# A change to a kernel

A Trainium2 kernel in raw Bass. Each change is traced through the code before it is run; then its result is given, and at the end why.

## The inputs

From the reference program:

~~~python
D_MODEL = 1024
BATCH = 1
SEQ = 512
DEPTH = 1
N_META = 16
BLOCK = 128
N_PAD = BLOCK - N_META
EPS = 1e-6
N_BRANCH = 4
SB_DIM = 64
SB_HEADS = D_MODEL // 128
SB_W = SB_HEADS * SB_DIM
RET_QK = 64
RET_V = 128
RET_HEADS = D_MODEL // 256
RET_QK_W = RET_HEADS * RET_QK
RET_V_W = RET_HEADS * RET_V
RW_DIM = 64
RW_HEADS = D_MODEL // 128
RW_W = RW_HEADS * RW_DIM
RW_W_LORA = 64
RW_A_LORA = 64
RW_V_LORA = 32
RW_G_LORA = 128
RW_IN = 3 * RW_W + RW_W_LORA + RW_A_LORA + RW_G_LORA
RW_LN_EPS = 64e-5
SW_DIM = 64
SW_QH = D_MODEL // 128
SW_KVH = SW_QH // 4
SW_G = SW_QH // SW_KVH
SW_Q_W = SW_QH * SW_DIM
SW_KV_W = SW_KVH * SW_DIM
WINDOW = 128
D_FF = 4 * D_MODEL
IN_SIZES = (SB_W, SB_W, SB_W,
            RET_QK_W, RET_QK_W, RET_V_W, RET_V_W,
            RW_IN,
            SW_Q_W, SW_KV_W, SW_KV_W,
            N_BRANCH * D_MODEL)
N_IN = 3 * SB_W + 2 * RET_QK_W + 2 * RET_V_W + RW_IN + SW_Q_W + 2 * SW_KV_W + N_BRANCH * D_MODEL
def setup_inputs(seed: int = 0) -> dict:
    key = jax.random.key(seed)
    keys = list(jax.random.split(key, 40))
    f32 = jnp.float32
    D = D_MODEL
    def nrm(shape, scale):
        return jax.random.normal(keys.pop(), shape, f32) * scale
    def gain(shape):
        return 1.0 + nrm(shape, 0.05)
    return {
        'x': nrm((BATCH, SEQ, D), 1.0),
        'meta': nrm((N_META, D), 1.0),
        'norm1_g': gain((DEPTH, D)),
        'w_in': nrm((DEPTH, D, N_IN), D ** -0.5),
        'rw_mu': jax.random.uniform(keys.pop(), (DEPTH, RW_IN), f32),
        'rw_w0': jax.random.uniform(keys.pop(), (DEPTH, RW_W), f32, -6.0, -1.0),
        'rw_w2': nrm((DEPTH, RW_W_LORA, RW_W), 0.5 * RW_W_LORA ** -0.5),
        'rw_a0': nrm((DEPTH, RW_W), 0.5),
        'rw_a2': nrm((DEPTH, RW_A_LORA, RW_W), 0.5 * RW_A_LORA ** -0.5),
        'rw_g2': nrm((DEPTH, RW_G_LORA, RW_W), RW_G_LORA ** -0.5),
        'rw_kk': 1.0 + nrm((DEPTH, RW_W), 0.1),
        'rw_ka': 1.0 + nrm((DEPTH, RW_W), 0.1),
        'rw_rk': nrm((DEPTH, RW_HEADS, RW_DIM), 0.1),
        'rw_ln_g': gain((DEPTH, RW_W)),
        'rw_ln_b': nrm((DEPTH, RW_W), 0.02),
        'rw_v0': nrm((DEPTH - 1, RW_W), 0.5),
        'rw_v1': nrm((DEPTH - 1, D, RW_V_LORA), D ** -0.5),
        'rw_v2': nrm((DEPTH - 1, RW_V_LORA, RW_W), 0.5 * RW_V_LORA ** -0.5),
        'sw_qn_g': gain((DEPTH, SW_DIM)),
        'sw_kn_g': gain((DEPTH, SW_DIM)),
        'sw_sink': nrm((DEPTH, SW_QH), 0.5),
        'p_sb': nrm((DEPTH, SB_W, D), SB_W ** -0.5),
        'p_ret': nrm((DEPTH, RET_V_W, D), RET_V_W ** -0.5),
        'p_rw': nrm((DEPTH, RW_W, D), RW_W ** -0.5),
        'p_sw': nrm((DEPTH, SW_Q_W, D), SW_Q_W ** -0.5),
        'w_o': nrm((DEPTH, D, D), D ** -0.5),
        'norm2_g': gain((DEPTH, D)),
        'w_up': nrm((DEPTH, D, D_FF), D ** -0.5),
        'w_down': nrm((DEPTH, D_FF, D), 0.5 * D_FF ** -0.5),
    }
def setup_inputs(seed=0):
    import zlib
    import numpy as np
    out = dict(_drawn_inputs(seed))
    spreads = {}
    factors = {'rw_w2': 8.0,
     'rw_kk': 2.827,
     'rw_ln_g': 4.39,
     'rw_ln_b': 8.0,
     'sw_qn_g': 8.0,
     'sw_kn_g': 8.0,
     'sw_sink': 8.0,
     'norm2_g': 2.855}
    for name, (base, spread) in spreads.items():
        noise = np.random.default_rng([zlib.crc32(name.encode()), seed]).standard_normal(out[name].shape)
        drawn = base * np.exp(spread * noise) if base else spread * noise
        out[name] = __import__('jax').numpy.asarray(drawn.astype(out[name].dtype))
    for name, factor in factors.items():
        out[name] = (out[name] * factor).astype(out[name].dtype)
    return out
~~~

## The kernel

This version passes the check below. Parts that the changes do not touch are left out, as marked.

~~~python
from contextlib import ExitStack
import numpy as np
import concourse.bass as bass
from concourse import mybir
ALU = mybir.AluOpType
ACT = mybir.ActivationFunctionType
AX = mybir.AxisListType
F32 = mybir.dt.float32
F32R = mybir.dt.float32r
P = 128
D = 1024
KD = D // P
T = 512
NB = T // P
N_META = 16
MB = 32
L = MB + T
# ... lines 18 to 21 left out
HD = 64
SBH = 8
RWH = 8
RETH = 4
SWH = 8
CH = 64
# ... lines 28 to 165 left out
def build(nc, x, meta, weights, lora, consts, params, out):
    with ExitStack() as ctx:
        cursor = [SBUF_BASE]
        def place(name, shape, dt=F32, at=None):
            size = 4 * int(np.prod(shape[1:]))
            size = (size + 31) // 32 * 32
            if at is None:
                at = cursor
            t = nc.alloc_sbuf_tensor_at(name, shape, dt, offset=at[0])
            at[0] += size
            assert at[0] <= SBUF_END, (name, at[0])
            return t
# ... lines 178 to 189 left out
        at = [region]
# ... lines 191 to 195 left out
        at = [region]
# ... lines 197 to 199 left out
        KR = place("rw_kappa_r", [P, 4, 2, L], at=at)
# ... lines 201 to 212 left out
        at = [mix_at]
        KT = place("rw_k_tok", [P, T], at=at)
        BT = place("rw_b_tok", [P, T], at=at)
        VT = place("rw_v_tok", [P, T], at=at)
        FK = place("rw_wz", [P, RWH, 2, HD], at=at)
        AM = place("rw_scores", [P, RWH, 4, CH], at=at)
        XX = place("rw_x", [P, RWH, CH], at=at)
# ... lines 220 to 228 stand in the diff
        post = {k: place("rwp_" + k, [P, T], at=at) for k in ("sq", "rs", "bon")}
        top = SBUF_END - 4 * (2 * T + KD * T + KD * T + 2 * 4 * T)
        at = [top]
        gtmp = place("gtmp", [P, 2, T], at=at)
# ... lines 233 to 239 left out
        at = [sb_at]
# ... lines 241 to 250 left out
        at = [top - 4 * (2 * T + 2 * L + T) - 32]
# ... lines 252 to 258 left out
        at = [region]
# ... lines 260 to 270 left out
        at = [region]
        dsc = place("sw_scores", [P, 2, 4, MB + 2 * P], at=at)
        dpm = place("sw_probs_meta", [P, 2, 4, MB], at=at)
        dpt = place("sw_probs_t", [P, 2, 2, T], at=at)
        dpmt = place("sw_probs_meta_t", [P, 2, P], at=at)
        dvmd = place("sw_vmd", [P, 2, 4, HD], at=at)
        dst_ = place("sw_stats", [P, 2, 5, 4], at=at)
        ysw = place("sw_y", [P, 4, T // 2], at=at)
        at = [max(at[0], ret_end)]
        dq = place("sw_q", [P, 4, T], at=at)
        dk = place("sw_k", [P, L], at=at)
        dv = place("sw_v", [P, NB, P], at=at)
# ... lines 283 to 289 left out
        at = [region]
# ... lines 291 to 297 left out
        pst = ctx.enter_context(nc.psum_tensor("pst", [P, 8, 512], F32))
        def scratch(name, shape):
            return nc.dram_tensor("wait_" + name, shape, F32).ap()
        spill = {"rgate": scratch("gate", (P, KD, T)), "bq": scratch("ret_q", (P, 2, T)),
# ... lines 302 to 304 left out
                 "dv": scratch("sw_v", (P, NB, P)), "dvm": scratch("sw_vm", (MB, P))}
        def sem(name):
            return ctx.enter_context(nc.semaphore(name))
# ... lines 308 to 314 left out
        dve_step, act_step, pool_step = sem("dve_step"), sem("act_step"), sem("pool_step")
        rs_ready = sem("rs_ready")
        hn_ready = sem("hn_ready")
        ht_done = sem("ht_done")
# ... lines 319 to 325 stand in the diff
        kkr_ready, kksq_ready, kksum_done, kkclamped, rn_ready = (
            sem("kkr_ready"), sem("kksq_ready"), sem("kksum_done"), sem("kkclamped"), sem("rn_ready"))
        lg_ready, e_ready, rw_elem = sem("lg_ready"), sem("e_ready"), sem("rw_elem")
        tok_done, tok_act, tok_dve = sem("tok_done"), sem("tok_act"), sem("tok_dve")
        am_done, am_ready = sem("am_done"), sem("am_ready")
        m_ready = [sem("m_ready0"), sem("m_ready1")]
        c1_done = [sem("c1_done0"), sem("c1_done1")]
        c1_copied = [sem("c1_copied0"), sem("c1_copied1")]
        tu_done = [sem("tu_done0"), sem("tu_done1")]
# ... lines 335 to 341 stand in the diff
        yf_ready, yh_ready, yl_ready = sem("yf_ready"), sem("yh_ready"), sem("yl_ready")
        merged_ready = sem("merged_ready")
        spill_copied = sem("spill_copied")
        spill_out = [sem("spill_out0"), sem("spill_out1")]
# ... lines 346 to 374 left out
        def C(name, lo=0, hi=None, rows=P):
            a, n = CONST_AT[name]
            return cst[0:rows, a + lo:a + (n if hi is None else hi)]
        def PAR(name, t):
            a, _ = PARAM_AT[name]
            return par[:, a + t:a + t + 1]
        ident = C("ident")
        headsum = C("headsum")
# ... lines 383 to 385 left out
        def four(row):
            return row.rearrange("p (h d) -> p h d", h=4)
# ... lines 388 to 500 left out
        def _(sp):
            for b in range(NB):
                if b == NB - 1:
                    sp.wait_ge(zeros_ready, 1)
# ... lines 505 to 522 left out
        def _(pool):
            nc.gpsimd.memset(xm[:], 0.0).then_inc(zeros_ready, 1)
# ... lines 525 to 554 left out
            def sw_values():
                pool.wait_ge(yl_ready, 12)
                pool.wait_ge(rsz_zeroed, 1)
                nc.gpsimd.memset(dvmd[:], 0.0).then_inc(pool_step, 1)
                pool.wait_ge(pool_step, 2)
                for kv in range(2):
                    for j in range(4):
                        pool.dma_start(dvmd[MB * j:MB * j + MB, kv, j, :], spill["dvm"][:, HD * kv:HD * kv + HD])\
# ... lines 563 to 567 left out
            def pieces(k):
                for _ in range(k):
                    n, part, parts = PIECES[piece[0]]
                    if part == parts - 1:
                        low(UNIT_NO[units_of(JOBS[n])[0]] + W_SLOTS)
                    piece[0] += 1
            def jobs(k):
                n = PIECES[piece[0]][0]
# ... lines 576 to 583 stand in the diff
                step = level0[b] + l
                for g in range(2):
                    if l == 0:
                        pool.wait_ge(am_ready, 4 * b + 2 * g + 2)
                    if step >= 2:
                        pool.wait_ge(x_ready[g], step - 1)
                    nc.gpsimd.tensor_tensor(
                        MM[0:n, step % 2, 4 * g:4 * g + 4, 0:m], AM[0:n, 4 * g:4 * g + 4, 2, 0:m],
                        C("levels", CH * l, CH * l + m, n).unsqueeze(1).broadcast_to([n, 4, m]),
# ... lines 593 to 608 left out
        def _(act):
            steps = [0]
            def link(ins):
                ins.then_inc(act_step, 1)
                steps[0] += 1
                act.wait_ge(act_step, steps[0])
            units = [0]
            def high(upto_unit):
                while units[0] < min(upto_unit, NU):
# ... lines 618 to 621 left out
                    nc.scalar.activation(w_hi[:, u % W_SLOTS, :], raw[:, u % RAW_SLOTS, :], ACT.Copy)\
# ... lines 623 to 628 left out
            for b in list(range(NB - 1)) + [NB, NB - 1]:
                r, src = (P, xt[:, b, :]) if b < NB else (MB, xm[:])
                act.wait_ge(xb_in[b] if b < NB else x_in, 16)
                link(A(sq0[0:r], src, ACT.Square, accum_out=ss0[0:r, b:b + 1]))
                link(A(rs0[0:r, b:b + 1], ss0[0:r, b:b + 1], ACT.Ln, scale=1.0 / D, bias=EPS))
                A(rs0[0:r, b:b + 1], rs0[0:r, b:b + 1], ACT.Exp, scale=-0.5).then_inc(rs_ready, 1)
            act.wait_ge(const_in, 32)
            for k in range(KD):
                act.wait_ge(ht_done, k + 1)
                A(h_hi[:, k, MB:L], pst[:, 2 + k % 4, :], ACT.Copy, scale=PAR("norm1_g", k)).then_inc(hhi_ready, 1)
                A(h_hi[:, k, 0:MB], pst[:, 6 + k % 2, 0:MB], ACT.Copy, scale=PAR("norm1_g", k)).then_inc(hhi_ready, 1)
# ... lines 640 to 643 left out
            act.wait_ge(cbuf_zeroed, 1)
            def c_copy(i):
# ... lines 646 to 649 left out
                A(halves(cbuf[:, i % 3, 1:L + 1]), pair(job_slot(n)), ACT.Copy).then_inc(c_copied, 1)
# ... lines 651 to 691 left out
            def spill_job(n):
# ... lines 693 to 697 left out
                func, scale, rows, to = ACT.Copy, 1.0, P, spill[kind]
                if kind == "bk" or kind == "dk":
                    src, n_ = pair(s), L
                    buf_in = halves(buf)
                    dst = to[:, a, :] if kind == "bk" else to
                else:
                    n_ = T
                    if kind == "rgate":
                        func, scale, dst = ACT.Tanh, 0.5, to[:, b, :]
                    elif kind in ("bv", "dv"):
                        n_ = 2 * P if kind == "bv" else P
                        cols = slice(n_ * a, n_ * a + n_)
                        if b:
                            dst = to[:, b - 1, cols]
                        else:
                            rows, dst = MB, spill[kind + "m"][:, cols]
                    else:
                        dst = to[:, a, :]
# ... lines 716 to 719 left out
                act.dma_start(dst, buf[0:rows, 0:n_]).then_inc(spill_out[i % 2], 16)
# ... lines 721 to 734 left out
            def job(n):
# ... lines 736 to 743 left out
                if kind == "aq":
                    A(sb_q[:, a, :], one, ACT.Copy, scale=float(HD) ** -0.5).then_inc(job_out[kind], 1)
                elif kind == "ak":
                    A(halves(sb_k[:, a, :]), two, ACT.Copy).then_inc(job_out[kind], 1)
                elif kind == "gate":
                    i = kind_no(n)
                    act.wait_ge(job_out["proj"], i + 1)
                    A(gate_t[:, b, :], one, ACT.Copy).then_inc(job_out[kind], 1)
# ... lines 752 to 792 left out
            def sb_end(grp):
                for t in (2 * grp, 2 * grp + 1):
# ... lines 795 to 798 left out
                    A(y_hi[:, t, :], pst[:, 1 + 2 * (t % 2), :], ACT.Copy).then_inc(yh_ready, 1)
# ... lines 800 to 804 left out
            def ret_out(b):
                if b:
                    act.wait_ge(ro_done, b)
                    A(ro[:, :, P * (b - 1):P * b], pst[:, 7 if b % 2 else 1, :].rearrange("p (h i) -> p h i", h=RETH),
                      ACT.Copy).then_inc(ro_ready, 1)
# ... lines 810 to 814 left out
            def ret_norm(h):
# ... lines 816 to 822 left out
                A(y_hi[:, h, :], ro[:, h, :], ACT.Copy).then_inc(yh_ready, 1)
# ... lines 824 to 839 left out
            def sw_keys():
                act.wait_ge(dn_ready, 1)
                act.wait_ge(ro_done, NB)
                for kv in range(2):
                    own, other = slice(HD * kv, HD * kv + HD), slice(HD - HD * kv, P - HD * kv)
                    act.dma_start(dk2[other, kv, :], dk[own, :]).then_inc(dk2_in, 16)
# ... lines 846 to 855 left out
            def sw_turn(i):
                act.wait_ge(dpt_done, i + 1)
                A(dpt[:, i % 2, 0, :], pst[:, 1, :], ACT.Copy).then_inc(dpt_act, 1)
            def sw_out(i):
                b, kv = i // 2, i % 2
                act.wait_ge(do_done, i + 1)
                o = pst[:, 6, P:3 * P].rearrange("p (t q) -> p t q", t=2)
                if i < YSW_STEPS:
                    A(ysw[:, 2 * kv:2 * kv + 2, P * b:P * b + P], o, ACT.Copy).then_inc(ysw_ready, 1)
# ... lines 865 to 868 left out
                A(y_hi[:, 2 * kv:2 * kv + 2, P * b:P * b + P], o, ACT.Copy).then_inc(yh_ready, 1)
                if i == YSW_STEPS:
                    act.wait_ge(ysw_ready, YSW_STEPS)
                    A(y_hi[:, :, 0:P * b], ysw[:], ACT.Copy).then_inc(yh_ready, 1)
# ... lines 873 to 875 left out
            def merge_tile(k):
# ... lines 877 to 879 left out
                A(h_hi[:, k, 0:T], merged[:, k, :], ACT.Copy, scale=0.5).then_inc(m_hi, 1)
            def norm2(b):
# ... lines 882 to 884 left out
                link(A(h2n[:, b, :], x2[:, b, :], ACT.Square, accum_out=ss2[:, 0, b:b + 1]))
                link(A(ss2[:, 1, b:b + 1], ss2[:, 0, b:b + 1], ACT.Ln, scale=1.0 / D, bias=EPS))
                A(ss2[:, 1, b:b + 1], ss2[:, 1, b:b + 1], ACT.Exp, scale=-0.5).then_inc(rs2_ready, 1)
            def norm2_turn(b):
                for k in range(KD):
                    if k % 4 == 0:
                        act.wait_ge(h2t_done, 2 * b + k // 4 + 1)
                    A(h_hi[:, k, P * b:P * b + P], norm2_psum(b, k), ACT.Copy, scale=PAR("norm2_g", k))\
                        .then_inc(h2hi_ready, 1)
            nc.scalar.preload_act_table_set("exp_and_others")
            for b, (n, c0) in enumerate(rw_blocks):
                m = chunks_of(b)[0][2]
                act.wait_ge(tok_done, 4 * b + 1)
                A(FK[0:n, :, 0, :], pst[0:n, 4, :].rearrange("p (h d) -> p h d", h=RWH), ACT.Copy).then_inc(tok_act, 1)
                act.wait_ge(tok_done, 4 * b + 2)
                A(VT[0:n, :], pst[0:n, 5, :], ACT.Copy).then_inc(tok_act, 1)
                fill = RW_FILL[b]
                pieces(fill["score"])
                for l in range(levels_of[b]):
                    for g in range(2 if l else 0):
                        act.wait_ge(c1_done[g], level0[b] + l + 1)
                        A(C1[0:n, 4 * g:4 * g + 4, 0:m], four(pst[0:n, 4 + 2 * g, 0:256])[:, :, 0:m], ACT.Copy)\
                            .then_inc(c1_copied[g], 1)
                    pieces(fill["c1"][l] + fill["tu"][l])
                for g in range(2):
                    act.wait_ge(f_done, 2 * b + g + 1)
                    A(FK[0:n, 4 * g:4 * g + 4, 1, :], four(pst[0:n, 4 + 2 * g, 0:256]), ACT.Copy).then_inc(f_copied, 1)
# ... lines 912 to 927 stand in the diff
            nc.scalar.preload_act_table_set("natural_log_exp_and_others")
            def post_square(t):
                act.wait_ge(postc_ready, t + 1)
                A(post["sq"][:], KR[:, t, 0, MB:L], ACT.Square).then_inc(postq_ready, 1)
            post_square(0)
            for t in range(4):
                act.wait_ge(postv_done, t + 1)
                link(A(post["rs"][:], pst[:, 7 - 4 * (t % 2), :], ACT.Ln, scale=1.0 / HD, bias=RW_LN_EPS))
# ... lines 936 to 940 left out
                A(y_hi[:, t, :], KR[:, t, 0, MB:L], ACT.Copy).then_inc(yh_ready, 1)
# ... lines 942 to 947 left out
        def _(dve):
            steps = [0]
            def link(ins):
                ins.then_inc(dve_step, 1)
                steps[0] += 1
                dve.wait_ge(dve_step, steps[0])
            V = nc.vector
            for i, b in enumerate(list(range(NB - 1)) + [NB, NB - 1]):
# ... lines 956 to 959 left out
            a, _ = PARAM_AT["rw_w0"]
            V.tensor_scalar(half_wa[:], par[:, a:a + 8], 0.5, None, ALU.mult).then_inc(par_ready, 1)
            a, _ = PARAM_AT["rw_ka"]
            V.tensor_scalar(one_minus_ka[:], par[:, a:a + 4], -1.0, 1.0, ALU.mult, ALU.add).then_inc(par_ready, 1)
# ... lines 964 to 973 left out
            V.memset(cbuf[:, :, 0:1], 0.0).then_inc(cbuf_zeroed, 1)
            def c_mix(i, dst):
                dve.wait_ge(c_copied, i + 1)
                cur = cbuf[:, i % 3, 1:L + 1]
                link(V.tensor_tensor(cdif[:], cbuf[:, i % 3, 0:L], cur, ALU.subtract))
                V.scalar_tensor_tensor(out=dst, in0=cdif[:], scalar=PAR("rw_mu", PHASE_C[i][1]), in1=cur,
                                       op0=ALU.mult, op1=ALU.add).then_inc(c_mixed, 1)
# ... lines 981 to 984 left out
            V.tensor_scalar(SG[:], SG[:], 1.0, 0.5, ALU.add, ALU.mult).then_inc(sg_ready, 1)
            for t in range(4):
                LAM, AA, LG, LGX, KKR, T1, SQ, RN, BB, E1, E2, E3 = (tt[k][:] for k in tmp_names)
                kt, rt = KH[:, t, :], KR[:, t, 1, :]
# ... lines 989 to 1026 left out
            def job(n):
# ... lines 1028 to 1039 left out
                elif kind == "proj":
# ... lines 1041 to 1044 left out
                    if a == br_order[0]:
                        V.scalar_tensor_tensor(out=merged[:, b, :], in0=gate_t[:, b, :], scalar=1.0, in1=one,
                                               op0=ALU.add, op1=ALU.mult).then_inc(job_out[kind], 1)
                    else:
                        V.scalar_tensor_tensor(out=gtmp[:, b % 2, :], in0=gate_t[:, b, :], scalar=1.0, in1=one,
                                               op0=ALU.add, op1=ALU.mult).then_inc(job_out[kind], 1)
# ... lines 1051 to 1053 left out
                elif kind == "wo":
                    dve.wait_ge(x2_in, 16)
                    dst = x2[:, b, 2 * P * a:2 * P * a + 2 * P]
                    V.tensor_tensor(dst, pst[:, 2 * s, 0:2 * P], dst, ALU.add).then_inc(job_out[kind], 1)
# ... lines 1058 to 1064 left out
                elif kind == "down":
                    c, kk = b
                    if kk == FH // 2 - 1:
                        dve.wait_ge(dense_done, n + 1)
                        for blk in range(NB):
                            dst = x2[:, blk, T * c:T * c + T]
# ... lines 1071 to 1079 left out
            def sb_meta(grp):
                dve.wait_ge(zm_ln, grp + 1)
                V.scalar_tensor_tensor(out=sb_sm[:], in0=pst[:, 7, :], scalar=0.0, in1=sb_em[:], op0=ALU.max,
                                       op1=ALU.add).then_inc(zm_sp, 1)
            def sb_z(h):
# ... lines 1085 to 1087 left out
                V.scalar_tensor_tensor(out=halves(sb_s[:, T:SB_N]), in0=pst[:, 5:7, 0:3 * P], scalar=0.0,
                                       in1=halves(sb_e[h % 2][:, T:SB_N]), op0=ALU.max, op1=ALU.add).then_inc(z_sp, 1)
            def sb_sums(h):
# ... lines 1091 to 1098 left out
                V.tensor_tensor(sb_cs[:, P:T], sb_s[:, P:T], sb_cs[:, c1:c2], ALU.add).then_inc(z_cs, 1)
# ... lines 1100 to 1113 left out
            def ret_scores(b):
# ... lines 1115 to 1119 left out
                if b:
                    dve.wait_ge(rs_done, b)
                    m = C("ret_mask").rearrange("p (h i) -> p h i", h=RETH)
                    for par_ in range(2):
                        V.tensor_tensor(rsc[:, par_:RETH:2, :], pst[:, 5 + par_, 0:2 * P].rearrange("p (h i) -> p h i", h=2),
                                        m[:, par_:RETH:2, :], ALU.mult).then_inc(rsc_ready, 1)
            def ret_out(b):
                if b < NB:
# ... lines 1128 to 1132 left out
                    for h in range(RETH):
                        r = slice(HD * (h % 2), HD * (h % 2) + HD)
                        V.scalar_tensor_tensor(out=rsz[r, h, :], in0=rsz[r, h, :], scalar=RET_CHUNK_DECAY[h],
                                               in1=pst[r, 4, 2 * P + P * (h // 2):3 * P + P * (h // 2)],
                                               op0=ALU.mult, op1=ALU.add).then_inc(rstate, 1)
# ... lines 1138 to 1152 left out
            def sw_keys():
                dve.wait_ge(dn_ready, 1)
                dve.wait_ge(ro_done, NB)
                for kv in range(2):
                    own = slice(HD * kv, HD * kv + HD)
                    V.tensor_copy(dk2[own, kv, :], dk[own, :]).then_inc(dk2_own, 1)
            def sw_scores(i):
                b, kv = i // 2, i % 2
# ... lines 1161 to 1180 left out
                V.tensor_tensor(st[:, 2, :], st[:, 0, :], sink, ALU.add).then_inc(dmx_ready, 1)
# ... lines 1182 to 1191 left out
            def sw_turn(i):
# ... lines 1193 to 1195 left out
                V.tensor_copy(dpmt[:, i % 2, :], pst[:, 7, P:2 * P]).then_inc(dpt_dve, 1)
            def sw_out(i):
                b, kv = i // 2, i % 2
                if i < YSW_STEPS:
                    return
                ts, cols = slice(2 * kv, 2 * kv + 2), slice(P * b, P * b + P)
                dve.wait_ge(yh_ready, y_count(BRANCH_SW) + i - YSW_STEPS + (1 if i == YSW_STEPS else 2))
                V.tensor_tensor(y_lo[:, ts, cols], pst[:, 6, P:3 * P].rearrange("p (t q) -> p t q", t=2),
                                y_hi[:, ts, cols].bitcast(F32), ALU.subtract)\
# ... lines 1205 to 1224 left out
            for b, (n, c0) in enumerate(rw_blocks):
# ... lines 1226 to 1230 left out
                for g in range(2):
                    for par_ in range(2):
                        dve.wait_ge(am_done, 4 * b + 2 * g + par_ + 1)
                        V.tensor_tensor(
                            AM[0:n, 4 * g + par_:4 * g + 4:2, :, 0:m],
                            pst[0:n, 4 + 2 * g + par_, :].rearrange("p (h q c) -> p h q c", h=2, q=4)[:, :, :, 0:m],
                            four(C("rw_mask", rows=n))[:, :, 0:m].unsqueeze(1).broadcast_to([n, 2, 4, m]),
                            ALU.mult).then_inc(am_ready, 1)
                idb = C("ident_chunk", 0, m, n).unsqueeze(1).broadcast_to([n, 4, m])
                for l in range(levels_of[b]):
                    for g in range(2):
                        hs = slice(4 * g, 4 * g + 4)
                        step = level0[b] + l
                        if l == 0:
                            dve.wait_ge(m_ready[g], step + 1)
                            V.tensor_tensor(XX[0:n, hs, 0:m], MM[0:n, step % 2, hs, 0:m], idb, ALU.add)
                            dve.wait_ge(c1_done[g], step + 1)
                            V.tensor_tensor(TT[0:n, hs, 0:m], four(pst[0:n, 4 + 2 * g, 0:256])[:, :, 0:m],
                                            idb, ALU.add).then_inc(x_ready[g], 1)
# ... lines 1250 to 1252 left out
                        if l < levels_of[b] - 1:
                            V.tensor_tensor(TT[0:n, hs, 0:m], TT[0:n, hs, 0:m],
                                            four(pst[0:n, 4 + 2 * g, 256:512])[:, :, 0:m], ALU.add)
                        V.tensor_tensor(XX[0:n, hs, 0:m], XX[0:n, hs, 0:m],
                                        four(pst[0:n, 5 + 2 * g, 0:256])[:, :, 0:m], ALU.add).then_inc(x_ready[g], 1)
                        dve.wait_ge(x_ready[g], step + 1)
                for g in range(2):
                    dve.wait_ge(wz_done, 2 * b + g + 1)
                    V.tensor_copy(FK[0:n, 4 * g:4 * g + 4, :, :],
                                  pst[0:n, 5 + 2 * g, :].rearrange("p (h a d) -> p h a d", h=4, a=2)).then_inc(wz_ready, 1)
                for g in range(2):
                    ts = slice(2 * g, 2 * g + 2)
                    for ci, (_, col, _) in enumerate(chunks_of(b)):
                        c = 2 * b - 1 + ci if b else 0
                        bank = 4 + 2 * g + ci
                        dve.wait_ge(mn_done, 2 + 4 * (b - 1) + 2 * g + ci + 1 if b else g + 1)
# ... lines 1269 to 1298 stand in the diff
                V.scalar_tensor_tensor(out=KR[:, t, 0, MB:L], in0=pst[:, 4 - 3 * (t % 2), :], scalar=-1.0 / HD,
                                       in1=KR[:, t, 0, MB:L], op0=ALU.mult, op1=ALU.add).then_inc(postc_ready, 1)
            post_center(0)
            for t in range(4):
                y = KR[:, t, 0, MB:L]
# ... lines 1304 to 1308 left out
                link(V.tensor_tensor(y, y, post["rs"][:], ALU.mult))
                link(V.tensor_scalar(y, y, PAR("rw_ln_g", t), PAR("rw_ln_b", t), ALU.mult, ALU.add))
                link(V.tensor_tensor(y, y, post["bon"][:], ALU.add))
# ... lines 1312 to 1324 left out
        def _(pe):
# ... lines 1326 to 1328 left out
            def product3(out, terms, first=True, final=True):
                for i, ((lh, ll), (rh, rl)) in enumerate(terms):
# ... lines 1331 to 1340 left out
            def feature_job(job, cols, part=0, parts=1):
# ... lines 1342 to 1344 left out
                for i, (c0, c1) in enumerate(cols):
# ... lines 1346 to 1481 left out
            SB_AT = [(4, 0), (5, 0), (6, 0), (6, 2 * P)]
            def sb_z(h):
# ... lines 1484 to 1486 left out
                for kb in range(NB):
                    bank, c = SB_AT[kb]
# ... lines 1489 to 1491 left out
            def sb_arg(h):
                pe.wait_ge(z_cs, h + 1)
                for kb in range(NB):
                    bank, c = SB_AT[kb]
# ... lines 1496 to 1498 left out
                    if kb < 3:
                        rhs = (sb_s if kb == 2 else sb_cs)[:, SB_COL[kb + 1]:SB_COL[kb + 1] + w - P]
                        last = M(pst[:, bank, c + P:c + w], C("neg_ones"), rhs, start=False, stop=True,
                                 skip_group_check=True)
# ... lines 1503 to 1508 left out
                last = M(pst[:, 7, :], C("carry_meta", o, o + P), sb_cs[:, 0:T], start=False, stop=True,
                         skip_group_check=True)
                if j == 3:
                    last.then_inc(zm_arg, 1)
            def sb_o(h):
# ... lines 1514 to 1520 left out
                bank = 1 + 2 * (t % 2)
# ... lines 1522 to 1574 left out
            def ret_sum(h):
                pe.wait_ge(rsq_ready, h + 1)
                M(pst[:, 4 + h % 2, :], C("neg_ones"), rsq[:, h % 2, :], start=True, stop=True).then_inc(rss_done, 1)
            def sw_sum(i):
# ... lines 1579 to 1582 left out
                else:
                    for hf in range(2):
                        last = M(pst[:, 1 + 2 * hf, 0:HL], headsum, dsq[:, 0, HL * hf:HL * hf + HL],
                                 start=True, stop=True)
                last.then_inc(dss_done, 1)
            def sw_scores(i):
                b, kv = i // 2, i % 2
# ... lines 1590 to 1597 left out
                for j in range(4):
                    h = 4 * kv + j
                    r = slice(HD * (h % 2), HD * (h % 2) + HD)
                    o = 2 * P * (j // 2)
                    M(pst[:, 4 + j % 2, o:o + w], dq[r, h // 2, P * b:P * b + P],
                      dk2[r, kv, MB + P * (b + 1) - w:MB + P * (b + 1)], start=True, stop=True)
                if i >= 2:
                    pe.wait_ge(ysw_ready, i - 1)
                for j in range(4):
                    h = 4 * kv + j
                    r = slice(HD * (h % 2), HD * (h % 2) + HD)
                    last = M(pst[:, 6 + j % 2, MB * (j // 2):MB * (j // 2) + MB], dq[r, h // 2, P * b:P * b + P],
                             dk2[r, kv, 0:MB], start=True, stop=True)
                last.then_inc(ds_done, 1)
            def sw_turn(i):
                b = i // 2
                pe.wait_ge(dp_ready, i + 1)
                own = MB + (P if b else 0)
# ... lines 1616 to 1618 left out
                for j in range(4):
                    p_ = dsc[:, i % 2, j, :]
                    c = slice(P * j, P * j + P)
                    nc.tensor.transpose(pst[:, 1, c], p_[:, own:own + P], ident)
# ... lines 1623 to 1626 left out
            def sw_out(i):
                b, kv = i // 2, i % 2
                pe.wait_ge(dpt_act, i + 1)
                pe.wait_ge(dpt_dve, i + 1)
                if i == 0:
                    pe.wait_ge(sw_in, 48)
                    pe.wait_ge(sw_vmd_ready, 16 * 8)
# ... lines 1634 to 1648 stand in the diff
                pe.wait_ge(h2n_ready, b + 1)
                if b >= 2:
                    pe.wait_ge(h2lo_ready, KD * (b - 1))
                for k in range(KD):
                    last = nc.tensor.transpose(norm2_psum(b, k), h2n[:, b, P * k:P * k + P], ident)
# ... lines 1654 to 1657 left out
            for b, (n, c0) in enumerate(rw_blocks):
                toks = slice(c0, c0 + n)
                chunks = chunks_of(b)
                m = chunks[0][2]
                for q, tile in enumerate((lambda t: KR[:, t, 0, toks], lambda t: RV[:, t, toks],
                                          lambda t: KH[:, t, toks], lambda t: BH[:, t, toks])):
                    if b >= 1:
                        pe.wait_ge(mn_ready, 1 + 4 * (b - 1))
                        pe.wait_ge(q_ready, min(2 * b - 1, NCHUNK - 1))
# ... lines 1667 to 1674 left out
                for g in range(2):
                    for ab, keys in ((0, KH), (1, BH)):
                        for t in (2 * g, 2 * g + 1):
                            for par_ in range(2):
                                r = slice(HD * par_, HD * par_ + HD)
                                o = 256 * (t % 2) + 128 * ab
                                for rows, col, _ in chunks:
                                    last = M(pst[rows, 4 + 2 * g + par_, o:o + 128]
                                             .rearrange("p (a c) -> p a c", a=2)[:, :, 0:m],
                                             keys[r, t, col:col + m], KR[r, t, :, col:col + m], start=True, stop=True)
# ... lines 1685 to 1688 left out
                for l in range(levels_of[b]):
                    step = level0[b] + l
                    for g in range(2):
# ... lines 1692 to 1694 left out
                        for h in range(4 * g, 4 * g + 4):
                            o = CH * (h % 4)
                            for rows, _, _ in chunks:
                                last = M(pst[rows, 4 + 2 * g, o:o + m], MM[rows, step % 2, h, 0:m],
                                         TT[rows, h, 0:m] if l else C("ident_chunk", 0, m)[rows],
# ... lines 1700 to 1702 left out
                    for g in range(2 if l else 0):
                        pe.wait_ge(c1_copied[g], step - b)
                        for h in range(4 * g, 4 * g + 4):
                            o = CH * (h % 4)
                            if l < levels_of[b] - 1:
                                for rows, _, _ in chunks:
                                    M(pst[rows, 4 + 2 * g, 256 + o:256 + o + m], XX[rows, h, 0:m], C1[rows, h, 0:m],
                                      start=True, stop=True)
                        for h in range(4 * g, 4 * g + 4):
                            o = CH * (h % 4)
                            for rows, _, _ in chunks:
                                last = M(pst[rows, 5 + 2 * g, o:o + m], C1[rows, h, 0:m], XX[rows, h, 0:m],
# ... lines 1715 to 1717 left out
                for g in range(2):
                    pe.wait_ge(x_ready[g], level0[b] + levels_of[b])
                    for h in range(4 * g, 4 * g + 4):
                        for rows, _, _ in chunks:
                            last = M(pst[rows, 4 + 2 * g, HD * (h % 4):HD * (h % 4) + HD], AM[rows, h, 0, 0:m],
                                     VT[rows, HD * h:HD * h + HD], start=True, stop=True)
                    last.then_inc(f_done, 1)
                pieces(fill["f"])
                for g in range(2):
                    pe.wait_ge(f_copied, 2 * b + g + 1)
                    for h in range(4 * g, 4 * g + 4):
                        for rows, _, _ in chunks:
                            last = M(pst[rows, 5 + 2 * g, P * (h % 4):P * (h % 4) + P].rearrange("p (a d) -> p a d", a=2),
                                     XX[rows, h, 0:m], FK[rows, h, :, :], start=True, stop=True)
                    last.then_inc(wz_done, 1)
# ... lines 1733 to 1776 stand in the diff
            def post_sum(t):
                M(pst[:, 4 - 3 * (t % 2), :], headsum, KR[:, t, 0, MB:L], start=True, stop=True).then_inc(post_done, 1)
            post_sum(0)
            for t in range(4):
# ... lines 1781 to 1794 left out
def host_layout(inp):
# ... lines 1796 to 1799 left out
    for name, n in PARAMS:
# ... lines 1801 to 1803 left out
        elif name == "sink":
            cols.append(np.broadcast_to(f(inp["sw_sink"])[0][None, :], (P, SWH)))
# ... lines 1806 to 1821 left out
~~~

## The check

Each version is built for the chip and then run in the instruction-level simulator with its race detector on. The run must end, and the outputs must be finite and agree with the reference within bounds. A version can fail by a data race, a semaphore race, a deadlock, NaN or inf, wrong values, a read of memory that it has not written, or a refusal by the build. The simulator fills memory that was never written with NaN and refuses most reads of bytes that still belong to an earlier tile. The race detector takes semaphore waits and drains, with what follows from them, as order. Queue order serves between TensorE's matmuls and transposes, except in the row-tile case below; on another engine it does not order a compute instruction's write after an earlier compute instruction's read, whatever the distance. It also counts as data races, when nothing orders them, two engines on one PSUM bank and 32-partition quadrant, reads included; two matmuls from different row tiles of one tiling mode into one bank and quadrant; and two Pool instructions in which different Q7 cores both read or both write the same 16 partitions, the cores being counted from each operand's start partition. A wait on an engine's compute instruction covers its earlier compute instructions. Most reads of SBUF or PSUM bytes last written under another tensor's name are refused, padding included.

## Change 1, to the kernel above

~~~diff
--- before.py
+++ after.py
@@ -220,9 +220,8 @@
         TT = place("rw_t", [P, RWH, CH], at=at)
         C1 = place("rw_c1", [P, RWH, CH], at=at)
         MM = place("rw_m", [P, 2, RWH, CH], at=at)
-        MD = place("rw_md", [P, 2, 4, P], at=at)
-        QD = place("rw_qd", [P, 2, 4, P], at=at)
-        QQ = place("rw_q", [P, 4, HD], at=at)
+        MD = place("rw_md", [P, 2, 4, HD], at=at)
+        QQ = place("rw_q", [P, 2, 4, HD], at=at)
         NG = place("rw_ng", [P, 2, 4, HD], at=at)
         stage = place("stage", [P, 2, L], at=at)
         at = [mix_at]
@@ -319,7 +318,7 @@
         hhi_ready = sem("hhi_ready")
         hlo_ready = sem("hlo_ready")
         par_ready = sem("par_ready")
-        zeros_ready, cbuf_zeroed, diag_zeroed = sem("zeros_ready"), sem("cbuf_zeroed"), sem("diag_zeroed")
+        zeros_ready, cbuf_zeroed = sem("zeros_ready"), sem("cbuf_zeroed")
         c_copied, c_mixed = sem("c_copied"), sem("c_mixed")
         wa_tanh, sg_tanh, sg_ready = sem("wa_tanh"), sem("sg_tanh"), sem("sg_ready")
         lora_done, lora_act = sem("lora_done"), sem("lora_act")
@@ -335,7 +334,7 @@
         x_ready = [sem("x_ready0"), sem("x_ready1")]
         f_done, f_copied, wz_done, wz_ready = sem("f_done"), sem("f_copied"), sem("wz_done"), sem("wz_ready")
         mn_done, mn_ready = sem("mn_done"), sem("mn_ready")
-        qn_done, q_ready, qd_ready = sem("qn_done"), sem("q_ready"), sem("qd_ready")
+        qn_done, q_ready = sem("qn_done"), sem("q_ready")
         yy_done, yy_copied = sem("yy_done"), sem("yy_copied")
         post_done, postc_ready, postq_ready, postv_done, postr_ready = (
             sem("post_done"), sem("postc_ready"), sem("postq_ready"), sem("postv_done"), sem("postr_ready"))
@@ -576,8 +575,6 @@
                 pieces(FIRST_PIECE.get(n + k, len(PIECES)) - FIRST_PIECE[n])
             low(UNIT_NO[units_of(PHASE_C[-1])[0]] + W_SLOTS)
             pool.wait_ge(rw_elem, 4)
-            nc.gpsimd.memset(MD[:], 0.0).then_inc(diag_zeroed, 1)
-            nc.gpsimd.memset(QD[:], 0.0).then_inc(diag_zeroed, 1)
             pool.wait_ge(table_in, 32)
             def level_mask(b, l):
                 n, m = rw_blocks[b][0], chunks_of(b)[0][2]
@@ -912,16 +909,6 @@
                 pieces(fill["f"] + fill["wz"] + fill["mn"] + fill["end"])
                 if b == 0:
                     continue
-                for ci in range(2):
-                    c = 2 * b - 1 + ci
-                    act.wait_ge(q_ready, c)
-                    if b == 1 and ci == 0:
-                        act.wait_ge(diag_zeroed, 2)
-                    if b >= 2:
-                        act.wait_ge(yy_done, 2 * (b - 1))
-                    for hf in range(2):
-                        r = slice(HD * hf, HD * hf + HD)
-                        A(QD[r, ci, :, HD * hf:HD * hf + HD], QQ[r, :, :], ACT.Copy).then_inc(qd_ready, 1)
                 for ci, (_, col, _) in enumerate(chunks_of(b)):
                     act.wait_ge(yy_done, 2 * (b - 1) + ci + 1)
                     A(KR[:, :, 0, col:col + CH], four(pst[:, 6 + ci, 0:256]), ACT.Copy).then_inc(yy_copied, 1)
@@ -1269,30 +1256,26 @@
                         gcb = GC[:, ts, c:c + 1].broadcast_to([P, 2, HD])
                         nps = pst[:, bank, 256:384].rearrange("p (h d) -> p h d", h=2)
                         if b == 0:
-                            V.tensor_tensor(QQ[:, ts, :], nps, gcb, ALU.mult).then_inc(q_ready if g else mn_ready, 1)
+                            V.tensor_tensor(QQ[:, 1, ts, :], nps, gcb, ALU.mult).then_inc(q_ready if g else mn_ready, 1)
                             continue
                         rr = KR[:, ts, 1, col:col + CH]
                         V.tensor_tensor(rr, rr, pst[:, bank, 0:128].rearrange("p (h d) -> p h d", h=2), ALU.add)
-                        for hf in range(2):
-                            r = slice(HD * hf, HD * hf + HD)
-                            V.tensor_tensor(MD[r, ci, ts, HD * hf:HD * hf + HD],
-                                            pst[r, bank, 128:256].rearrange("p (h d) -> p h d", h=2),
-                                            C("ident_chunk")[r].unsqueeze(1).broadcast_to([HD, 2, HD]), ALU.add)
+                        V.tensor_tensor(MD[:, ci, ts, :], pst[:, bank, 128:256].rearrange("p (h d) -> p h d", h=2),
+                                        C("ident_chunk").unsqueeze(1).broadcast_to([P, 2, HD]), ALU.add)
                         V.tensor_tensor(NG[:, ci, ts, :], nps, gcb, ALU.mult).then_inc(mn_ready, 1)
                 if b == 0:
                     dve.wait_ge(q_ready, 1)
-                    dve.wait_ge(diag_zeroed, 2)
                     continue
                 for ci in range(2):
                     c = 2 * b - 1 + ci
                     if c == NCHUNK - 1:
                         continue
+                    nxt = QQ[:, (c + 1) % 2]
                     dve.wait_ge(qn_done, c)
-                    dve.wait_ge(qd_ready, 2 * c)
                     dve.wait_ge(mn_ready, 1 + 4 * b)
-                    link(V.tensor_tensor(QQ[:], four(pst[:, 4 + ci, 0:256]),
+                    link(V.tensor_tensor(nxt, four(pst[:, 4 + ci, 0:256]),
                                          GC[:, :, c:c + 1].broadcast_to([P, 4, HD]), ALU.mult))
-                    V.tensor_tensor(QQ[:], QQ[:], NG[:, ci], ALU.add).then_inc(q_ready, 1)
+                    V.tensor_tensor(nxt, nxt, NG[:, ci], ALU.add).then_inc(q_ready, 1)
                     dve.wait_ge(q_ready, c + 1)
             def post_center(t):
                 dve.wait_ge(post_done, 3 * t + 1)
@@ -1634,15 +1617,17 @@
                 else:
                     pe.wait_ge(ysw_ready, i)
                 vc = slice(HD * kv, HD * kv + HD)
+                o = [pst[HD * par_:HD * par_ + HD, 6, P:3 * P].rearrange("p (t q) -> p t q", t=2) for par_ in range(2)]
+                def pick(which, par_):
+                    return dpt[:, i % 2, which, :].rearrange("p (t s q) -> p s t q", t=2, s=2)[:, par_]
                 for par_ in range(2):
-                    o = pst[HD * par_:HD * par_ + HD, 6, P:3 * P].rearrange("p (t q) -> p t q", t=2)
-                    def pick(which):
-                        return dpt[:, i % 2, which, :].rearrange("p (t s q) -> p s t q", t=2, s=2)[:, par_]
-                    M(o, dv[:, b, vc], pick(0), start=True, stop=True)
-                    if b:
-                        M(o, dv[:, b - 1, vc], pick(1), start=False, stop=True, skip_group_check=True)
-                    for t in range(2):
-                        last = M(o[:, t], dvmd[:, kv, 2 * t + par_, :], dpmt[:, i % 2, :], start=False, stop=True,
+                    M(o[par_], dv[:, b, vc], pick(0, par_), start=True, stop=True)
+                if b:
+                    for par_ in range(2):
+                        M(o[par_], dv[:, b - 1, vc], pick(1, par_), start=False, stop=True, skip_group_check=True)
+                for t in range(2):
+                    for par_ in range(2):
+                        last = M(o[par_][:, t], dvmd[:, kv, 2 * t + par_, :], dpmt[:, i % 2, :], start=False, stop=True,
                                  skip_group_check=True)
                 last.then_inc(do_done, 1)
             def norm2_turn(b):
@@ -1733,44 +1718,58 @@
                 pieces(fill["wz"])
                 for g in range(2):
                     pe.wait_ge(wz_ready, 2 * b + g + 1)
-                    for ci, (rows, _, _) in enumerate(chunks):
-                        bank = 4 + 2 * g + ci
-                        for h in range(4 * g, 4 * g + 4):
-                            out_rows = slice(HD * (h % 2), HD * (h % 2) + HD)
-                            cc = HD * (h // 2 % 2)
-                            hc = slice(HD * h, HD * h + HD)
-                            if b:
+                    for t in (2 * g, 2 * g + 1):
+                        cc = HD * (t % 2)
+                        quarters = [(4 + 2 * g + ci, rows, slice(HD * par_, HD * par_ + HD), 2 * t + par_,
+                                     slice(HD * (2 * t + par_), HD * (2 * t + par_) + HD))
+                                    for ci, (rows, _, _) in enumerate(chunks) for par_ in range(2)]
+                        if b:
+                            for bank, rows, out_rows, h, hc in quarters:
                                 M(pst[out_rows, bank, cc:cc + CH], FK[rows, h, 0, :], AM[rows, h, 3, :],
                                   start=True, stop=True)
+                            for bank, rows, out_rows, h, hc in quarters:
                                 M(pst[out_rows, bank, 128 + cc:128 + cc + HD], FK[rows, h, 0, :], BT[rows, hc],
                                   start=True, stop=True)
+                        for bank, rows, out_rows, h, hc in quarters:
                             M(pst[out_rows, bank, 256 + cc:256 + cc + HD], KT[rows, hc], VT[rows, hc],
                               start=True, stop=False)
+                        for bank, rows, out_rows, h, hc in quarters:
                             last = M(pst[out_rows, bank, 256 + cc:256 + cc + HD], BT[rows, hc], FK[rows, h, 1, :],
                                      start=False, stop=True)
-                        last.then_inc(mn_done, 1)
+                            if t % 2 and h % 2:
+                                last.then_inc(mn_done, 1)
                     pieces(fill["end" if g else "mn"])
                 if b == 0:
                     continue
                 pe.wait_ge(mn_ready, 1 + 4 * b)
-                for ci, (rows, _, _) in enumerate(chunks):
-                    for h in range(RWH):
-                        dst = pst[HD * (h % 2):HD * (h % 2) + HD, 6 + ci, CH * (h // 2):CH * (h // 2) + CH]
-                        M(dst, VT[rows, HD * h:HD * h + HD], AM[rows, h, 1, :], start=(h < 2), stop=True,
-                          skip_group_check=True)
-                        M(dst, FK[rows, h, 1, :], AM[rows, h, 3, :], start=False, stop=True, skip_group_check=True)
                 for ci, (_, col, _) in enumerate(chunks):
                     c = 2 * b - 1 + ci
                     pe.wait_ge(q_ready, c)
                     if c < NCHUNK - 1:
                         for t in range(4):
-                            last = M(pst[:, 4 + ci, HD * t:HD * t + HD], MD[:, ci, t, :], QQ[:, t, :],
-                                     start=True, stop=True)
+                            for par_ in range(2):
+                                r = slice(HD * par_, HD * par_ + HD)
+                                last = M(pst[r, 4 + ci, HD * t:HD * t + HD], MD[r, ci, t, :], QQ[r, c % 2, t, :],
+                                         start=True, stop=True)
                         last.then_inc(qn_done, 1)
-                    pe.wait_ge(qd_ready, 2 * c)
+                    if ci == 0:
+                        for t in range(4):
+                            for own in range(2):
+                                for cj, (rows, _, _) in enumerate(chunks):
+                                    for par_ in range(2):
+                                        h = 2 * t + par_
+                                        dst = pst[HD * par_:HD * par_ + HD, 6 + cj, CH * t:CH * t + CH]
+                                        if own:
+                                            M(dst, FK[rows, h, 1, :], AM[rows, h, 3, :], start=False, stop=True,
+                                              skip_group_check=True)
+                                        else:
+                                            M(dst, VT[rows, HD * h:HD * h + HD], AM[rows, h, 1, :], start=(t == 0),
+                                              stop=True, skip_group_check=True)
                     for t in range(4):
-                        last = M(pst[:, 6 + ci, CH * t:CH * t + CH], QD[:, ci, t, :], KR[:, t, 1, col:col + CH],
-                                 start=False, stop=True, skip_group_check=True)
+                        for par_ in range(2):
+                            r = slice(HD * par_, HD * par_ + HD)
+                            last = M(pst[r, 6 + ci, CH * t:CH * t + CH], QQ[r, c % 2, t, :], KR[r, t, 1, col:col + CH],
+                                     start=False, stop=True, skip_group_check=True)
                     last.then_inc(yy_done, 1)
             pe.wait_ge(yy_copied, 2 * NB)
             pe.wait_ge(sg_ready, 1)
~~~

### Trace

1. Hunks in order.
 - Placement: MD shrinks to [P,2,4,HD], QD goes, QQ becomes [P,2,4,HD].
 - Semaphores `diag_zeroed` and `qd_ready` go.
 - Pool: the two memsets of MD and QD go.
 - Act: the QQ to QD copies go, with waits on `q_ready`, `diag_zeroed`, `yy_done`.
 - DVE: MD is written full height without a diagonal; QQ is double-buffered by c % 2; the waits on `diag_zeroed` and `qd_ready` go.
 - PE `sw_out`: matmul order changes in bank 6.
 - PE mn section: order over (ci, par_) quarters, banks 4 to 7, `mn_done`.
 - PE state section: 64-row matmuls for qn (bank 4+ci) and yy (bank 6+ci); the score-times-value products move after the first qn.

2. Space. Bytes per partition: MD falls from 4096 to 2048, QD gives back 2048, QQ grows from 1024 to 2048. The total falls by 3072 bytes, so no limit is approached.

3. First writers. Does MD still need zeros? The qn matmul reads `MD[r, ci, t, :]`, HD columns wide, and DVE writes `MD[:, ci, ts, :]` for both g and all 128 partitions, with `mn_ready` 1+4b awaited before qn. All bytes read are written. QQ slot 1 is written at b == 0 for ts 0:2 and 2:4; c = 1 reads `QQ[r, c % 2]`, slot 1, after `q_ready` 1, which follows both writes on DVE. The DVE wait on `q_ready` 1 also stands. `ident_chunk` on all rows was read earlier as two halves, so the same bytes are used.

4. QQ reuse. At c, DVE writes slot (c+1)%2, last read by the yy matmuls of c-1. DVE first waits `qn_done` c, whose increment is on a PE matmul issued after yy of c-1, and a wait covers the earlier instructions of that engine. c = 1 writes slot 0, with no earlier reader; c = 2 writes slot 1 after qn 2, which follows yy 1. The in-place addition of NG has a `link` in between. That slot is safe without `qd_ready`.

5. Semaphore counts. `qn_done` reaches c after chunk c; the last chunk has neither a qn nor a DVE update. `mn_done`: within each g, the increments occur at t = 2g+1, h odd, once per ci, ci 0 first. That is 1 per g at b = 0 (one chunk) and 2 per g afterwards, matching `2 + 4 * (b - 1) + 2 * g + ci + 1`. `yy_done` is one per chunk as before. No cycle: qn c needs `q_ready` c, which needs qn c-1.

6. The mn section. Bank 4+2g+ci takes only operands on `rows` of chunk ci, so each bank sees a single row tile while its quarters alternate. Accumulation: for a given t, KT·VT starts in each of the (bank, half) pairs, and BT·FK accumulates next with no start to that bank and half in between. The bit clearing by a start is per bank and written quadrants in the Trainium skill's PSUM page, so par_ 0 and 1 are independent. DVE may read the ci = 0 bank when its increment arrives; the remaining quarter is for the other bank. Fine.

7. `sw_out`. dv, dpt, dvmd and dpmt are used over all 128 partitions, so no row tiles differ. Starts are at partitions 0:64 and 64:128 of bank 6, disjoint quadrants, and the accumulations follow in queue order. `pick` now takes par_ explicitly. No fault.

8. qn. `M(pst[r, 4 + ci, ...], MD[r, ci, t, :], QQ[r, c % 2, t, :])`: row tile 0 writes partitions 0:64, row tile 64 writes 64:128. Distinct quadrants. Earlier writes to bank 4+ci by mn came from row tile ci into both halves, but `pe.wait_ge(mn_ready, 1 + 4 * b)` follows DVE's reads after `mn_done`, so they are ordered by semaphores.

9. yy, with b = 1, ci = 0, c = 1. After qn, the ci == 0 block writes, for cj = 0, rows of chunk 0. The lines of `chunks_of` are not printed, but `pst[rows, ...]` with n = 128 and CH = 64 has the two chunks at partitions 0:64 and 64:128. `dst = pst[HD * par_:..., 6 + cj, ...]`, so the (cj = 0, par_ = 1) matmuls read FK and AM, or VT and AM, on partitions 0:64 (row tile 0) and write partitions 64:128 of bank 6.

10. Next comes `M(pst[r, 6 + ci, ...], QQ[r, c % 2, t, :], KR[r, t, 1, ...], start=False ...)`. With ci = 0, par_ = 1, the operands are on partitions 64:128 (row tile 64), and the output is again partitions 64:128 of bank 6. Both kinds of matmul have 64 rows and 64 output columns of the array, hence one tiling mode. Is anything between them? The last row-tile-0 write to that half is t = 3, own = 1, cj = 0, par_ = 1; after it come two cj = 1 matmuls, QQ t = 0 par_ = 0, and then the QQ t = 0 par_ = 1 matmul. No `pe.wait_ge` stands between. The only wait, `q_ready` c, precedes the block. Queue order does not serve across row tiles, and the Trainium skill's PSUM page says different row tiles may not access one bank at once and software must synchronise them.

11. Could the old code have had the same pair? The removed yy matmul took `QD[:, ci, t, :]`, all 128 rows, with a zero-padded diagonal. That is a different tiling mode, so queue order sufficed. Elsewhere the kernel keeps to one row tile per bank and quadrant, for example `4 + 2 * g + par_` with `keys[r, ...]` in the scores.

12. ci = 1, c = 2. Bank 7 has row tile 64 (cj = 1) writing partitions 0:64 with par_ = 0, then QQ row tile 0 writing the same half. Between them is `pe.wait_ge(q_ready, 2)`, met by DVE after `qn_done` 1, and that qn precedes the moved block on PE. So it does not cover the products, and this pair is unordered too, as in every later block.

13. Other yy points. Starts at t == 0, own = 0 clear bank 6+cj and its half before anything accumulates there; later t overwrite clear columns. Act's copy of bank 6 waits `yy_done` while PE has moved to banks 5 and 7. These hold.

14. Weighing. Buffers, counts and values check out. The pair of step 10 is unordered on every schedule from the first full block: two row tiles of one tiling mode writing one PSUM bank and quadrant, which the race detector reports. The forecast is a data race, first in bank 6 at b = 1.

Verdict before the run: it fails with a data race (chance of passing: 7 in 100).

### Result

The version failed with a data race.

~~~text
PsumBankConflict: PSUM bank conflict (core 0): PE WRITE(pst) and the earlier PE WRITE(pst) both use PSUM bank 6, partitions 64-95, and nothing orders them: the earlier instruction is PE instruction #1678 and engine PE is only synchronized with PE instructions through #1616. PSUM collision: two Tensor Engine matmuls from different row tiles (stationary operands at SBUF partitions 0 and 64, tiling mode 64x64) write the same PSUM bank quadrant (partitions 64-127 and 64-127) without ordering. The PE array runs different row tiles of one tiling mode concurrently; on trn2 this is NRT error 1004 (PSUM_COLLISION) at 4 or more fp32 columns per matmul and silently wrong sums at 1-2 columns.
Prior Instruction I-6174 :  PE Matmult out=[dt.float32@pst_set+265408:[[4096, 64], [1, 64]]] in=[dt.float32@rw_scores_93_set+1984:[[2048, 64], [1, 64]], dt.float32@rw_wz_92_set+960:[[1024, 64], [1, 64]]] start_tensor_calc=False stop_tensor_calc=True tile_size=(64, 64) tile_position=(0, 64) 
Current Instruction I-6178 :  PE Matmult out=[dt.float32@pst_set+265216:[[4096, 64], [1, 64]]] in=[dt.float32@rw_kappa_r_67_set+279104:[[4352, 64], [1, 64]], dt.float32@rw_q_99_set+33024:[[512, 64], [1, 64]]] start_tensor_calc=False stop_tensor_calc=True tile_size=(64, 64) tile_position=(64, 64) 
~~~

## Trying a fix

Steps 9 and 10 found this fault: I-6174 is the t = 3, cj = 0, par_ = 1 product from FK and AM, tile_position (0, 64), and I-6178 the QQ matmul at (64, 64), both in bank 6, partitions 64-127. One wait after the products also orders step 12's pair in bank 7.

~~~diff
--- before.py
+++ after.py
@@ -335,5 +335,5 @@
         f_done, f_copied, wz_done, wz_ready = sem("f_done"), sem("f_copied"), sem("wz_done"), sem("wz_ready")
         mn_done, mn_ready = sem("mn_done"), sem("mn_ready")
-        qn_done, q_ready = sem("qn_done"), sem("q_ready")
+        qn_done, q_ready, own_done = sem("qn_done"), sem("q_ready"), sem("own_done")
         yy_done, yy_copied = sem("yy_done"), sem("yy_copied")
         post_done, postc_ready, postq_ready, postv_done, postr_ready = (
@@ -1761,9 +1761,11 @@
                                         dst = pst[HD * par_:HD * par_ + HD, 6 + cj, CH * t:CH * t + CH]
                                         if own:
-                                            M(dst, FK[rows, h, 1, :], AM[rows, h, 3, :], start=False, stop=True,
-                                              skip_group_check=True)
+                                            last = M(dst, FK[rows, h, 1, :], AM[rows, h, 3, :], start=False, stop=True,
+                                                     skip_group_check=True)
                                         else:
                                             M(dst, VT[rows, HD * h:HD * h + HD], AM[rows, h, 1, :], start=(t == 0),
                                               stop=True, skip_group_check=True)
+                        last.then_inc(own_done, 1)
+                        pe.wait_ge(own_done, b)
                     for t in range(4):
                         for par_ in range(2):
~~~

The last product increments `own_done` once per block from b = 1, so the count is b. The wait covers every earlier product and stands before the QQ matmuls of both chunks, which closes banks 6 and 7. It waits only on issued work, so no cycle arises. One semaphore joins after two were removed. The remaining risk is the shifted `NG` and `stage`, whose first writers' waits are in left-out lines; that weighs little. Chance of passing: 85 in 100.

The patched version passed the check.

The pass confirms the wait on `own_done`, which covers the products of both chunks. The patch cures the fault; it was not run on a chip. The wait also holds back matmuls that needed none, such as those of bank 6 with par_ = 0. The forecast is wrong on `NG`: its first writer's wait, `dve.wait_ge(mn_done, ...)`, is printed. For `stage` it guessed at left-out lines. No printed line shows another unordered pair.

## Why change 1 failed

The deciding rule comes from the check and the message: queue order does not serve between two matmuls from different row tiles of one tiling mode into one PSUM bank and quadrant. Formerly `QD[:, ci, t, :]` used all 128 rows, a different tiling mode, which protected these lines.

A chip is exposed too: the PSUM page of the Trainium skill gives error 1004 from 4 fp32 columns, and these write 64. Whether this exact spacing collides is not run.

The trace in hindsight. Step 10 decided it, naming the very pair and the three matmuls between. Step 2 is false in "QD gives back 2048": [P,2,4,P] is 4096 bytes, so the fall is 2048 + 4096 − 1024 = 5120, against "The total falls by 3072 bytes". Step 6 is false in "the remaining quarter is for the other bank": after the ci = 0 increment two quarters remain, both for the other bank. Step 11 is false in "Elsewhere the kernel keeps to one row tile per bank and quadrant": in a full block the products `AM[rows, h, 0, 0:m]` write bank 4, partitions 64-127, from row tile 64, and the later mn matmuls of chunk 0 write there from row tile 0, with the waits on `f_copied` and `wz_ready` between them.

Step 9 inferred the chunk rows because `chunks_of` is left out; the message confirms it for chunk 0. Step 12's pair in bank 7 follows from the code, but no run reported it; the patched version's same wait covers it, since the counted matmul is the last of both chunks' products.

To carry over. Where matmuls that use only part of the array's rows write one PSUM bank and quadrant, accumulating or not, compare their operands' start partitions. Between two from different row tiles of one tiling mode, look for a semaphore wait that covers the earlier one, or an explicit drain. Splitting a zero-padded 128-row matmul into 64-row halves can create such a pair.
